# A change to a kernel

A Trainium2 kernel in raw Bass. Each change is traced through the code before it is run; then its result is given, and at the end why.

## The inputs

From the reference program:

~~~python
D_MODEL = 1024
BATCH = 1
SEQ = 512
DEPTH = 1
DEC_BATCH = 1
DEC_SEQ = 32
PAST_LEN = 1024
CHUNK = 64
LEFT_CHUNKS = 8
ATT_WINDOW = LEFT_CHUNKS * CHUNK
A_HEADS = 8
A_HEAD_DIM = 64
A_WIDTH = A_HEADS * A_HEAD_DIM
REL_CLIP = 128
R_HEADS = 4
R_KEY_DIM = 128
R_VAL_DIM = 128
R_WIDTH = R_HEADS * R_VAL_DIM
ROPE_BASE = 10000.0
D_FF = 4 * D_MODEL
NORM_EPS = 1e-6
GN_EPS = 1e-6
IN_SPLITS = (A_WIDTH, A_WIDTH, A_WIDTH, R_HEADS * R_KEY_DIM, R_HEADS * R_KEY_DIM, R_WIDTH, R_WIDTH, D_MODEL, D_MODEL)
IN_COLS = sum(IN_SPLITS)
IN_OFFSETS = tuple(int(o) for o in np.cumsum(IN_SPLITS)[:-1])
kernel_name = 'chunkband_relbias_attn_retention_hybrid_step'
_drawn_inputs = setup_inputs
def setup_inputs(seed: int = 0) -> dict:
    key = jax.random.key(seed)
    ks = jax.random.split(key, 18)
    def nrm(k, shape, scale):
        return scale * jax.random.normal(k, shape, jnp.float32)
    cache_len = min(ATT_WINDOW, PAST_LEN)
    return {
        'x_prompt': nrm(ks[0], (BATCH, SEQ, D_MODEL), 1.0),
        'x_sample': nrm(ks[1], (DEC_BATCH, DEC_SEQ, D_MODEL), 1.0),
        'cache_attn_k': nrm(ks[2], (DEPTH, DEC_BATCH, cache_len, A_HEADS, A_HEAD_DIM), 1.0),
        'cache_attn_v': nrm(ks[3], (DEPTH, DEC_BATCH, cache_len, A_HEADS, A_HEAD_DIM), 1.0),
        'state_retention': nrm(ks[4], (DEPTH, DEC_BATCH, R_HEADS, R_KEY_DIM, R_VAL_DIM), 1.0),
        'norm_mix_pre': 1.0 + nrm(ks[5], (DEPTH, D_MODEL), 0.05),
        'w_in': nrm(ks[6], (DEPTH, D_MODEL, IN_COLS), D_MODEL ** -0.5),
        'rel_bias_table': nrm(ks[7], (DEPTH, A_HEADS, 2 * REL_CLIP + 1), 0.5),
        'w_attn_out': nrm(ks[8], (DEPTH, A_WIDTH, D_MODEL), A_WIDTH ** -0.5),
        'w_ret_out': nrm(ks[9], (DEPTH, R_WIDTH, D_MODEL), R_WIDTH ** -0.5),
        'w_o': nrm(ks[10], (DEPTH, D_MODEL, D_MODEL), D_MODEL ** -0.5),
        'norm_mix_post': 1.0 + nrm(ks[11], (DEPTH, D_MODEL), 0.05),
        'norm_ffn_pre': 1.0 + nrm(ks[12], (DEPTH, D_MODEL), 0.05),
        'w_ff_up': nrm(ks[13], (DEPTH, D_MODEL, D_FF), D_MODEL ** -0.5),
        'w_ff_down': nrm(ks[14], (DEPTH, D_FF, D_MODEL), D_FF ** -0.5),
        'norm_ffn_post': 1.0 + nrm(ks[15], (DEPTH, D_MODEL), 0.05),
    }
def setup_inputs(seed=0):
    import zlib
    import numpy as np
    out = dict(_drawn_inputs(seed))
    spreads = {}
    factors = {}
    for name, (base, spread) in spreads.items():
        noise = np.random.default_rng([zlib.crc32(name.encode()), seed]).standard_normal(out[name].shape)
        drawn = base * np.exp(spread * noise) if base else spread * noise
        out[name] = jnp.asarray(drawn.astype(out[name].dtype))
    for name, factor in factors.items():
        out[name] = (out[name] * factor).astype(out[name].dtype)
    return out
~~~

## The kernel

This version passes the check below. Parts that the changes do not touch are left out, as marked.

~~~python
from contextlib import ExitStack
import concourse.bass as bass
import numpy as np
from concourse import mybir
D = 1024
P = 128
KT = D // P
SEQ, DEC = 512, 32
T = SEQ + DEC
HALF = T // 2
TILES = [(0, P), (P, P), (2 * P, P), (3 * P, P), (SEQ, DEC)]
AH, AD = 8, 64
PAIRS = AH // 2
CACHE = 512
RH, RD = 4, 128
# ... lines 16 to 18 left out
EPS = 1e-6
IN_COLS = 5632
D_FF = 4 * D
STAGE = 2 * P
RC = 136
NEG = -1.0e30
Z_AQ, Z_AK, Z_AV, Z_GATE, Z_SPARE, Z_RQ, Z_RK, Z_RV, Z_RG, Z_SLOTS = 0, 4, 8, 4, 12, 20, 24, 28, 32, 36
def shape_constants():
    f = np.float32
    ident = np.eye(P, dtype=f)
    flip = np.ascontiguousarray(ident[::-1])
# ... lines 30 to 35 left out
    rope = np.zeros((P, 2, T), f)
    rope[:half, 0] = rope[half:, 0] = cos
    rope[half:, 1] = -sin
    rope[:half, 1] = sin
    decay = np.zeros((P, RH, RC), f)
# ... lines 41 to 50 stand in the diff
class Order:
    def __init__(self, eng, sem):
        self.eng, self.sem, self.base, self.n = eng, sem, 0, 0
    def after(self, ins):
        ins.then_inc(self.sem, 1)
        self.n += 1
        self.eng.wait_ge(self.sem, self.base + self.n)
    def flatten(self):
        self.base, self.n = self.base + self.n, 0
    def body(self, i, per):
        self.start = self.base
        self.base, self.n, self.per = self.start + i * per, 0, per
    def leave(self, count):
        assert self.n == self.per, (self.n, self.per)
        self.base, self.n = self.start + count * self.per, 0
def build(nc, a, outs):
    fp, fr = mybir.dt.float32, mybir.dt.float32r
    ALU, ACT, AX = mybir.AluOpType, mybir.ActivationFunctionType, mybir.AxisListType
    ctx = ExitStack()
    with ctx:
        def sem(name):
            return ctx.enter_context(nc.semaphore(name))
# ... lines 73 to 76 left out
        def place(name, shape, dtype=fp, at=None):
            size = 4 * int(np.prod(shape[1:]))
            size += -size % 32
            where = top[0] if at is None else at
            if at is None:
                top[0] += size
                assert top[0] <= first + arena_bytes, (name, top[0] - first - arena_bytes)
            ends[name] = where + size
            return nc.alloc_sbuf_tensor_at(name, shape, dtype, offset=where)
        ends = {}
        xT = place("xT", [P, KT, T])
        act_hi = place("act_hi", [P, KT, T], fr)
        act_lo = place("act_lo", [P, KT, T], fr)
        w_raw = place("w_raw", [P, 2, KT, STAGE])
        w_hi = place("w_hi", [P, 2, KT, P], fr)
        w_lo = place("w_lo", [P, 2, KT, P], fr)
        rstd = place("rstd", [P, T])
        sqsum = place("sqsum", [P, T])
# ... lines 95 to 100 stand in the diff
        mid_hi = place("mid_hi", [P, KT, T], fr, at=z_at + 4 * T * Z_RQ)
        mid_lo = place("mid_lo", [P, KT, T], fr, at=z_at + 4 * T * (Z_RQ + KT))
        y_mix = place("y_mix", [P, KT, T], at=z_at + 4 * T * Z_GATE)
        y_ffn = place("y_ffn", [P, KT, T], at=z_at + 4 * T * (Z_GATE + KT))
        y_out = place("y_out", [P, 5, D], at=z_at + 4 * T * Z_RQ)
        x_nat = place("x_nat", [P, 5, D], at=z_at)
        hankel = place("hankel", [P, AH, 2 * P], at=z_at + 4 * T * Z_RQ)
# ... lines 108 to 116 stand in the diff
        v_cache = place("v_cache", [P, 4, P])
        q_pad = place("q_pad", [P, 2, T])
        k_pair = place("k_pair", [P, T])
# ... lines 120 to 124 left out
        att_nat = place("att_nat", [P, 5, P])
        neg_max = place("neg_max", [P, 8])
        row_sum = place("row_sum", [P, 8])
# ... lines 128 to 137 stand in the diff
        rope_a = place("rope_a", [P, T])
        rope_b = place("rope_b", [P, T])
        rk_nat = place("rk_nat", [P, 5, P])
# ... lines 141 to 156 left out
        relu = place("relu", [P, 2, T])
        relu2 = place("relu2", [P, 2, T])
        acc = [ctx.enter_context(nc.psum_tensor(f"acc{i}", [P, 2, 512], fp)) for i in range(2)]
# ... lines 160 to 174 stand in the diff
        scores_mm, max_ready, probs_ready = sem("scores_mm"), sem("max_ready"), sem("probs_ready")
# ... lines 176 to 182 stand in the diff
        ret_n_ready, ret_tr, retT_ready, state_out = sem("ret_n_ready"), sem("ret_tr"), sem("retT_ready"), sem("state_out")
        in_hi, in_lo, gates_ready, merge_ready, mid_hi_r, mid_lo_r = (
            sem("in_hi"), sem("in_lo"), sem("gates_ready"), sem("merge_ready"), sem("mid_hi_ready"), sem("mid_lo_ready"))
        sq_ready, sq_added = sem("sq_ready"), sem("sq_added")
        scaled_ready, x1_ready, h2_hi, h2_lo = sem("scaled_ready"), sem("x1_ready"), sem("h2_hi"), sem("h2_lo")
        relu2_ready, f_hi, f_lo = sem("relu2_ready"), sem("f_hi"), sem("f_lo")
# ... lines 189 to 195 stand in the diff
        def evacuated(eng, g, j):
            eng.wait_ge(acc_free, 4 * g + j + 3)
        w_in_v = a["w_in"].rearrange("(k p) n -> p k n", p=P)
# ... lines 199 to 209 left out
        def x_psum(t):
            n = TILES[t][1]
            if t in (0, 1):
                return acc[t][:].rearrange("p n (k c) -> p (n k) c", k=4)
            if t in (2, 3):
                return wk[:, 1024 * (t - 2):1024 * (t - 1)].rearrange("p (k c) -> p k c", k=KT)
            return acc[0][:, 0, 0:KT * n].rearrange("p (k c) -> p k c", k=KT)
# ... lines 217 to 219 left out
        def _(sp):
            for t, (s, n) in enumerate(TILES):
                src = a["x_prompt"][0, s:s + n, :] if t < 4 else a["x_sample"][0]
                sp.dma_start(x_nat[0:n, t, :], src).then_inc(x_in[t], 16)
            def load(buf, src_a, src_b, col):
                sp.dma_start(w_raw[:, buf, 0:4, :], src_a[:, :, bass.ds(col, STAGE)]).then_inc(w_in_sem[buf], 16)
                sp.dma_start(w_raw[:, buf, 4:8, :], src_b[:, :, bass.ds(col, STAGE)]).then_inc(w_in_sem[buf], 16)
            def load_body(g, src_a, src_b, col):
# ... lines 228 to 235 stand in the diff
                load_body(i + G_MERGE, w_ao_v, w_ro_v, 512 * i)
            with sp.Fori(0, 2) as i:
                load_body(i + G_WO, w_o_v[:, 0:4], w_o_v[:, 4:8], 512 * i)
# ... lines 239 to 244 left out
            for m in range(KT):
                sp.wait_ge(out_nat[m % 2], m // 2 + 1)
                cols = slice(P * m, P * m + P)
                sp.dma_start(outs["y_prompt"][0].rearrange("(t p) c -> p t c", p=P)[:, :, cols], y_out[:, 0:4, cols]).then_inc(y_stored, 16)
                sp.dma_start(outs["y_sample"][0][:, cols], y_out[0:DEC, 4, cols]).then_inc(y_stored, 16)
            sp.wait_ge(y_stored, 32 * KT)
        @block.gpsimd
# ... lines 252 to 262 stand in the diff
            pool.wait_ge(table_filled, 1)
# ... lines 264 to 285 stand in the diff
                    pool.wait_ge(sq_ready, k + 1)
                    ins = pool.tensor_tensor(sqsum[:], sqsum[:], sq[:, m % 2, :], ALU.add)
                    ins.then_inc(sq_added, 1)
                    pool.wait_ge(sq_added, k + 3)
# ... lines 290 to 296 stand in the diff
                pool.tensor_tensor(xT[:, m, :], xT[:, m, :], scaled[:, m % 2, :], ALU.add).then_inc(x1_ready, 1)
                pool.wait_ge(sq_ready, KT + m + 1)
                pool.tensor_tensor(sqsum[:], sqsum[:], sq[:, m % 2, :], ALU.add).then_inc(sq_added, 1)
                pool.wait_ge(sq_added, KT + m + 3)
            add_squares(3)
            for m in range(KT):
                pool.wait_ge(scaled_ready, KT + m + 1)
                pool.tensor_tensor(y_ffn[:, m, :], xT[:, m, :], scaled[:, m % 2, :], ALU.add).then_inc(outT_ready, 1)
        @block.scalar
        def _(act):
            order = Order(act, act_order)
            def split_hi(u, v, wait_load=None):
                if wait_load is not None:
                    act.wait_ge(w_in_sem[v // 2], wait_load)
                act.activation(w_hi[:, v % 2], w_raw[:, v // 2, :, P * (v % 2):P * (v % 2) + P], ACT.Copy).then_inc(hi_ready, 1)
            def split_ahead(g, j):
# ... lines 313 to 338 stand in the diff
            def exps(i, e):
                for k, t in enumerate(ORDER):
# ... lines 341 to 343 left out
                    act.activation(probs[0:n, P_COL[t]:P_COL[t] + WIDTH[t]], wk[0:n, S_COL[t]:S_COL[t] + WIDTH[t]],
                                   ACT.Exp, bias=neg_max[0:n, t:t + 1], accum_out=row_sum[0:n, t:t + 1]).then_inc(probs_ready, 1)
            def probsT_copy(i, e):
                act.wait_ge(pT_mm, 6 * i + 3 * e + 2)
                act.activation(probsT[:, 512:1024], wk[:, 512:1024], ACT.Copy).then_inc(pT_b, 1)
            def store_kv(i):
                for nat, ready, stored, name in ((k_nat, k_nat_ready, k_out, "new_k"), (v_nat, v_nat_ready, v_out, "new_v")):
# ... lines 351 to 353 left out
                    act.dma_start(outs[name + "_sample"][:, bass.ds(P * i, P)], nat[0:DEC, 4, :]).then_inc(stored, 16)
            with act.Fori(0, PAIRS) as i:
                g = i + G_RET
                act.wait_ge(attT_ready, i + 1)
# ... lines 358 to 361 left out
                act.wait_ge(v_out, 32 * i + 32)
                act.activation(v_nat[:, 0:4, :], wk[:, 1024:1536].rearrange("p (t c) -> p t c", t=4), ACT.Copy)
                act.activation(v_nat[0:DEC, 4, :], wk[0:DEC, 1536:1664], ACT.Copy).then_inc(v_nat_ready, 1)
# ... lines 365 to 367 left out
                probsT_copy(i, 0)
                split_ahead(g, 2)
# ... lines 370 to 379 stand in the diff
                act.activation(rv_nat[0:DEC, 4, :], wk[0:DEC, 1536:1664], ACT.Copy).then_inc(rv_nat_ready, 1)
                split_ahead(g, 1)
                act.wait_ge(ret_a_ready, i + 1)
                act.dma_start(outs["new_state_prompt"][bass.ds(i, 1)].rearrange("h d e -> (h d) e"), states[:, 3, :]).then_inc(state_out, 16)
                act.dma_start(outs["new_state_sample"][bass.ds(i, 1)].rearrange("h d e -> (h d) e"), state_new[:]).then_inc(state_out, 16)
# ... lines 385 to 387 left out
                act.activation(gn_std[0:DEC, 4:5], gn_std[0:DEC, 4:5], ACT.Sqrt).then_inc(gn_root, 1)
                split_ahead(g, 3)
            act.wait_ge(mm_done, 4 * G_MERGE)
            for k in range(KT):
                if k == 4:
                    act.wait_ge(retT_ready, RH + 1)
                if k == 0:
                    act.wait_ge(attT_ready, PAIRS + 1)
                act.activation(act_hi[:, k, :], z[:, k if k < 4 else Z_RQ + k - 4, :], ACT.Copy).then_inc(in_hi, 1)
# ... lines 397 to 450 left out
        def _(pe):
            def column_tile(g, j, hi, lo, kt=range(KT), dst=None, first_=True, last=True, before=None):
                dst = acc[j % 2] if dst is None else dst
                if first_:
                    pe.wait_ge(lo_ready, 4 * g + j + 1)
                    pe.wait_ge(acc_free, 4 * g + j + 1)
                ks = list(kt)
                for k in ks:
                    if before:
                        before(k)
                    for n in range(2):
                        cols = slice(HALF * n, HALF * n + HALF)
                        pe.matmul(dst[:, n, 0:HALF], w_hi[:, j % 2, k, :], hi[:, k, cols], start=(k == ks[0]), stop=False)
                    for n in range(2):
                        cols = slice(HALF * n, HALF * n + HALF)
                        pe.matmul(dst[:, n, 0:HALF], w_hi[:, j % 2, k, :], lo[:, k, cols], start=False, stop=False)
                    for n in range(2):
                        cols = slice(HALF * n, HALF * n + HALF)
                        ins = pe.matmul(dst[:, n, 0:HALF], w_lo[:, j % 2, k, :], hi[:, k, cols], start=False, stop=(k == ks[-1]))
                if last:
                    ins.then_inc(mm_done, 1)
# ... lines 472 to 478 stand in the diff
                    pe.wait_ge(x_copied, 1)
                ps = x_psum(t)
                for k in range(KT):
                    ins = tr(ps[:, k, :], x_nat[0:n, t, P * k:P * k + P])
                ins.then_inc(x_tr, 1)
            pe.wait_ge(cache_k_in, 16)
            pe.wait_ge(x_copied, 4)
            for p in range(PAIRS):
# ... lines 487 to 511 stand in the diff
                    q = q_pad[:, e, s:s + n]
                    if t < 4:
# ... lines 514 to 548 left out
                return ins
            with pe.Fori(0, PAIRS) as i:
# ... lines 551 to 556 stand in the diff
                column_tile(g, 1, act_hi, act_lo)
                pe.wait_ge(k_nat_ready, i + 1)
# ... lines 559 to 570 left out
                ins.then_inc(att_tr, 1)
            with pe.Fori(0, RH) as i:
# ... lines 573 to 578 stand in the diff
                to_natural(rv, 1024).then_inc(rkv_tr, 1)
                column_tile(g, 1, act_hi, act_lo)
# ... lines 581 to 603 left out
            pe.wait_ge(retT_ready, RH + 1)
# ... lines 605 to 610 left out
            with pe.Fori(0, 2) as i:
                for j in range(4):
                    def merge_split(k):
                        pe.wait_ge(mid_lo_r, k + 1)
# ... lines 615 to 623 stand in the diff
                with pe.Fori(0, 2) as i:
                    for j in range(4):
                        column_tile(G_FFN + 4 * c + i, j, act_hi, act_lo, before=h2_split if j == 0 else None)
                def hidden_split(k):
                    pe.wait_ge(f_lo, 8 * c + k + 3)
# ... lines 629 to 631 left out
            with pe.Fori(0, 3) as c:
                ffn(c, False)
# ... lines 634 to 639 stand in the diff
                    pe.wait_ge(rstd_ready, 4)
                else:
# ... lines 642 to 646 left out
        def _(dve):
            order = Order(dve, dve_order)
            def copy(out, in_):
                return dve.tensor_scalar(out, in_, 1.0, None, ALU.mult)
            def split_lo(u, v):
                dve.wait_ge(hi_ready, u + 1)
                dve.tensor_tensor(w_lo[:, v % 2], w_raw[:, v // 2, :, P * (v % 2):P * (v % 2) + P],
                                  w_hi[:, v % 2].bitcast(fp), ALU.subtract).then_inc(lo_ready, 1)
            def split_ahead(g, j):
                split_lo(4 * g + j + 2, (j + 2) % 4)
            def to_z(g, j, slot):
# ... lines 658 to 688 stand in the diff
                for group, tiles in enumerate(((3,), (2, 0), (1, 4))):
                    for t in tiles:
# ... lines 691 to 694 left out
                        ins = dve.tensor_tensor(near, near, bias[0:n, bass.ds(h, 1), b:b + w].rearrange("p a c -> p (a c)"), ALU.add)
# ... lines 696 to 700 left out
            def probsT_copies(i, e):
# ... lines 702 to 705 left out
                dve.tensor_copy(probsT[0:DEC, 1408:1440], wk[0:DEC, 1408:1440]).then_inc(pT_c, 1)
# ... lines 707 to 715 left out
            with dve.Fori(0, PAIRS) as i:
                g = i + G_RET
                order.body(i, 8)
                for e in range(2):
                    rows = slice(AD * e, AD * e + AD)
# ... lines 721 to 773 stand in the diff
                                  head_c[:, 0:P].unsqueeze(1).to_broadcast([P, 4, P]), ALU.mult)
                dve.tensor_tensor(ret_a[0:DEC, SEQ:T], wk[0:DEC, SEQ:T], head_c[0:DEC, 0:DEC], ALU.mult)
                order.after(dve.tensor_copy(states[:, 0, :], wk[:, 1024:1024 + RD]))
                for t in range(1, 4):
                    order.after(dve.scalar_tensor_tensor(states[:, t, :], states[:, t - 1, :], head_c[:, P + 3:P + 4],
                                                         wk[:, 1024 + RD * t:1024 + RD * t + RD], ALU.mult, ALU.add))
# ... lines 780 to 786 stand in the diff
                    ins = dve.bn_stats(gn_stats[0:n, t, :], ret_o[0:n, t, :])
                order.after(ins)
# ... lines 789 to 793 left out
                dve.tensor_scalar(gn_std[0:DEC, 4:5], gn_mv[0:DEC, 4, 1:2], EPS, None, ALU.add).then_inc(gn_var, 1)
                dve.wait_ge(gn_root, i + 1)
                dve.reciprocal(gn_rstd[:, 0:4], gn_std[:, 0:4])
                order.after(dve.reciprocal(gn_rstd[0:DEC, 4:5], gn_std[0:DEC, 4:5]))
                for t, (s, n) in enumerate(TILES):
# ... lines 799 to 807 stand in the diff
            for k in range(KT):
                dve.wait_ge(in_hi, k + 1)
                dve.tensor_tensor(act_lo[:, k, :], z[:, k if k < 4 else Z_RQ + k - 4, :], act_hi[:, k, :].bitcast(fp), ALU.subtract)\
                    .then_inc(in_lo, 1)
# ... lines 812 to 818 stand in the diff
                                      z[:, bass.ds(Z_GATE + m, 1), :].rearrange("p a (n c) -> p (a n) c", n=2), ALU.mult)
                    ins = dve.tensor_tensor(halves(part_b[:]), wk_halves[j % 2][:, :, 0:HALF],
                                            z[:, bass.ds(Z_GATE + KT + m, 1), :].rearrange("p a (n c) -> p (a n) c", n=2), ALU.mult)
# ... lines 822 to 836 stand in the diff
                dve.scalar_tensor_tensor(act_lo[:, m, :], xT[:, m, :], gains[:, 2, m:m + 1], act_hi[:, m, :].bitcast(fp),
                                         ALU.mult, ALU.subtract).then_inc(h2_lo, 1)
# ... lines 839 to 846 left out
            norm(2)
            def up(c, i):
# ... lines 849 to 867 stand in the diff
                    up(c, i)
                with dve.Fori(0, 2) as i:
# ... lines 870 to 876 left out
            def natural(m):
                dve.wait_ge(out_tr, m + 1)
                dve.tensor_copy(y_out[:, 0:4, P * m:P * m + P], out_psum(m)[:, 0:SEQ].rearrange("p (t c) -> p t c", t=4))
                dve.tensor_copy(y_out[0:DEC, 4, P * m:P * m + P], out_psum(m)[0:DEC, SEQ:5 * P]).then_inc(out_nat[0], 1)
# ... lines 881 to 918 left out
~~~

## The check

Each version is built for the chip and then run in the instruction-level simulator with its race detector on. The run must end, and the outputs must be finite and agree with the reference within bounds. A version can fail by a data race, a semaphore race, a deadlock, NaN or inf, wrong values, a read of memory that it has not written, or a refusal by the build. The simulator fills memory that was never written with NaN and refuses most reads of bytes that still belong to an earlier tile. The race detector takes semaphore waits and drains, with what follows from them, as order. Queue order serves between TensorE's matmuls and transposes, except in the row-tile case below; on another engine it does not order a compute instruction's write after an earlier compute instruction's read, whatever the distance. It also counts as data races, when nothing orders them, two engines on one PSUM bank and 32-partition quadrant, reads included; two matmuls from different row tiles of one tiling mode into one bank and quadrant; and two Pool instructions in which different Q7 cores both read or both write the same 16 partitions, the cores being counted from each operand's start partition. A wait on an engine's compute instruction covers its earlier compute instructions. Most reads of SBUF or PSUM bytes last written under another tensor's name are refused, padding included.

## Change 1, to the kernel above

~~~diff
--- before.py
+++ after.py
@@ -41,10 +41,11 @@
     t = np.arange(P)
     for h in range(RH):
         lg = np.log1p(-np.exp2(-5.0 - h))
-        decay[:, h, :P] = np.where(t[None, :] >= t[:, None], np.exp(-(t[:, None] + 1.0) * lg), 0.0)
+        key = RD ** -0.5
+        decay[:, h, :P] = np.where(t[None, :] >= t[:, None], key * np.exp(-(t[:, None] + 1.0) * lg), 0.0)
         decay[:, h, P] = np.exp((t + 1.0) * lg)
-        decay[:, h, P + 1] = np.exp((P - 1.0 - t) * lg)
-        decay[:DEC, h, P + 2] = np.exp((DEC - 1.0 - t[:DEC]) * lg)
+        decay[:, h, P + 1] = key * np.exp((P - 1.0 - t) * lg)
+        decay[:DEC, h, P + 2] = key * np.exp((DEC - 1.0 - t[:DEC]) * lg)
         decay[:, h, P + 3] = np.exp(P * lg)
         decay[:, h, P + 4] = np.exp(DEC * lg)
     return {"ident": ident, "flip": flip, "ones": np.ones((P, P), f), "rope": rope, "decay": decay}
@@ -95,6 +96,11 @@
         ident = place("ident_sb", [P, P])
         ones = place("ones_sb", [P, P])
         gains = place("gains_sb", [P, 4, KT])
+        tok_var = place("tok_var", [P, 8])
+        tok_rstd = place("tok_rstd", [P, 8])
+        rope = place("rope_sb", [P, 2, T])
+        decay = place("decay_sb", [P, RH, RC])
+        state_in = place("state_in", [P, RH, RD])
         z_at = top[0]
         z = place("z", [P, Z_SLOTS, T])
         work_at = top[0]
@@ -108,9 +114,9 @@
         k_cache = place("k_cache", [P, 4, AH * AD], at=ends["hankel"])
         table_row = place("table_row", [AH, 3 * P], at=ends["k_cache"])
         flip = place("flip_sb", [P, P], at=ends["table_row"])
-        xg = place("xg", [P, KT, P], at=ends["flip_sb"])
-        xsq = place("xsq", [P, KT, P], at=ends["xg"])
-        assert ends["x_nat"] <= z_at + 4 * T * Z_SPARE and ends["xsq"] <= work_at
+        xg = place("xg", [P, 2, KT, P], at=ends["flip_sb"])
+        x_waste = place("x_waste", [P, 2, D], at=ends["xg"])
+        assert ends["x_nat"] <= z_at + 4 * T * Z_SPARE and ends["x_waste"] <= work_at
         bias = place("bias", [P, AH, 2 * P], at=z_at + 4 * T * Z_SPARE)
         kcT = place("kcT", [P, PAIRS, CACHE], at=ends["bias"])
         assert ends["kcT"] <= z_at + 4 * T * Z_RQ
@@ -128,10 +134,8 @@
         row_inv = place("row_inv", [P, 8])
         att_end = top[0]
         top[0] = work_at
-        rope = place("rope_sb", [P, 2, T])
-        decay = place("decay_sb", [P, RH, RC])
         head_c = place("head_c", [P, RC])
-        state_in = place("state_in", [P, RH, RD])
+        gate_sig = place("gate_sig", [P, T])
         rq = place("rq", [P, T])
         rk = place("rk", [P, T])
         rv = place("rv", [P, T])
@@ -160,15 +164,16 @@
         wk = ctx.enter_context(nc.psum_tensor("wk", [P, 2048], fp))
         wk_halves = [wk[:, 1024 * i:1024 * i + 1024].rearrange("p (n c) -> p n c", n=2) for i in range(2)]
         table_ext = nc.dram_tensor("table_ext", (AH, 3 * P), fp, kind="Internal").ap()
-        const_in = sem("const_in")
+        ident_in, const_in = sem("ident_in"), sem("const_in")
         x_in = [sem(f"x_in{t}") for t in range(5)]
         w_in_sem = [sem("w_loaded0"), sem("w_loaded1")]
         cache_k_in, table_in, table_filled, table_out, hankel_in = (
             sem("cache_k_in"), sem("table_in"), sem("table_filled"), sem("table_out"), sem("hankel_in"))
-        x_tr, x_copied, xg_ready, x_hi, x_lo, x_sq, x_sum = (
-            sem("x_tr"), sem("x_copied"), sem("xg_ready"), sem("x_hi"), sem("x_lo"), sem("x_sq"), sem("x_sum"))
+        x_tr, x_copied, xg_ready, x_hi, x_lo, x_sum_act, x_sum_dve, var_clear = (
+            sem("x_tr"), sem("x_copied"), sem("xg_ready"), sem("x_hi"), sem("x_lo"), sem("x_sum_act"), sem("x_sum_dve"), sem("var_clear"))
         kc_tr, kc_ready, bias_mm, bias_ready = sem("kc_tr"), sem("kc_ready"), sem("bias_mm"), sem("bias_ready")
-        sum_mm, var_ready, std_ready, rstd_ready = sem("sum_mm"), sem("var_ready"), sem("std_ready"), sem("rstd_ready")
+        sum_mm, var_ready, std_ready, tok_rstd_ready, spread_mm, rstd_ready = (
+            sem("sum_mm"), sem("var_ready"), sem("std_ready"), sem("tok_rstd_ready"), sem("spread_mm"), sem("rstd_ready"))
         hi_ready, lo_ready, mm_done, acc_free = sem("hi_ready"), sem("lo_ready"), sem("mm_done"), sem("acc_free")
         dve_order, act_order, pool_order = sem("dve_order"), sem("act_order"), sem("pool_order")
         pair_ready, kv_tr, k_nat_ready, v_nat_ready = sem("pair_ready"), sem("kv_tr"), sem("k_nat_ready"), sem("v_nat_ready")
@@ -176,7 +181,7 @@
         pT_mm, pT_a, pT_b, pT_c = sem("pT_mm"), sem("pT_a"), sem("pT_b"), sem("pT_c")
         pv_mm, att_nat_ready, att_tr, attT_ready = sem("pv_mm"), sem("att_nat_ready"), sem("att_tr"), sem("attT_ready")
         k_out, v_out, v_cache_in = sem("k_out"), sem("v_out"), sem("v_cache_in")
-        ret_const_in, gate_sig = sem("ret_const_in"), sem("gate_sig")
+        ret_const_in, gate_sig_ready, swish_ready, rotated = sem("ret_const_in"), sem("gate_sig_ready"), sem("swish_ready"), sem("rotated")
         ret_ready, rkv_tr, rk_nat_ready, rv_nat_ready = sem("ret_ready"), sem("rkv_tr"), sem("rk_nat_ready"), sem("rv_nat_ready")
         ret_s_mm, ret_a_ready, ret_o_mm, gn_var, gn_root = (
             sem("ret_s_mm"), sem("ret_a_ready"), sem("ret_o_mm"), sem("gn_var"), sem("gn_root"))
@@ -189,7 +194,7 @@
         outT_ready, out_tr, y_stored, y_zero = sem("outT_ready"), sem("out_tr"), sem("y_stored"), sem("y_zero")
         out_nat = [sem("out_nat_even"), sem("out_nat_odd")]
         block = ctx.enter_context(nc.Block())
-        CREDITS = {k_out: 32, v_out: 32, state_out: 32, attT_ready: 1, retT_ready: 1, sq_added: 2, f_lo: 2, acc_free: 2}
+        CREDITS = {k_out: 32, v_out: 32, state_out: 32, attT_ready: 1, retT_ready: 1, ret_o_mm: 1, sq_added: 2, f_lo: 2, acc_free: 2}
         G_RET, G_GATE, G_MERGE, G_WO, G_FFN = 3, 7, 11, 13, 15
         def halves(ap):
             return ap.rearrange("p (n c) -> p n c", n=2)
@@ -228,8 +233,12 @@
                 for buf in range(2):
                     sp.wait_ge(lo_ready, 4 * g - 2 + 2 * buf)
                     load(buf, src_a, src_b, col + STAGE * buf)
-            for buf in range(2):
-                load(buf, w_in_v[:, 0:4], w_in_v[:, 4:8], STAGE * buf)
+            load(0, w_in_v[:, 0:4], w_in_v[:, 4:8], 0)
+            sp.dma_start(k_cache[:], a["cache_attn_k"].rearrange("(t p) c -> p t c", p=P)).then_inc(cache_k_in, 16)
+            load(1, w_in_v[:, 0:4], w_in_v[:, 4:8], STAGE)
+            sp.dma_start(rope[:], a["rope"]).then_inc(ret_const_in, 16)
+            sp.dma_start(decay[:], a["decay"]).then_inc(ret_const_in, 16)
+            sp.dma_start(state_in[:], a["state_retention"].rearrange("h d e -> d h e")).then_inc(ret_const_in, 16)
             with sp.Fori(1, G_MERGE) as g:
                 load_body(g, w_in_v[:, 0:4], w_in_v[:, 4:8], 512 * g)
             with sp.Fori(0, 2) as i:
@@ -252,11 +261,6 @@
         def _(pool):
             order = Order(pool, pool_order)
             pool.dma_start(table_row[:, 0:TABLE], a["rel_bias_table"]).then_inc(table_in, 16)
-            pool.dma_start(ident[:], a["ident"]).then_inc(const_in, 16)
-            pool.dma_start(ones[:], a["ones"]).then_inc(const_in, 16)
-            pool.dma_start(flip[:], a["flip"]).then_inc(const_in, 16)
-            pool.dma_start(gains[:], a["gains"]).then_inc(const_in, 16)
-            pool.dma_start(k_cache[:], a["cache_attn_k"].rearrange("(t p) c -> p t c", p=P)).then_inc(cache_k_in, 16)
             pool.wait_ge(table_in, 16)
             pool.tensor_copy(table_row[:, TABLE:3 * P],
                              table_row[:, TABLE - 1:TABLE].to_broadcast([AH, 3 * P - TABLE])).then_inc(table_filled, 1)
@@ -264,22 +268,34 @@
             pool.dma_start(table_ext, table_row[:]).then_inc(table_out, 16)
             pool.wait_ge(table_out, 16)
             pool.dma_start(hankel[:], bass.AP(table_ext.tensor, 1, [[1, P], [3 * P, AH], [1, 2 * P]])).then_inc(hankel_in, 16)
-            pool.wait_ge(const_in, 64)
-            for t, (s, n) in enumerate(TILES):
-                pool.wait_ge(x_copied, t + 1)
-                if t:
-                    pool.wait_ge(x_lo, t)
-                pool.tensor_tensor(xg[:, :, 0:n], xT[:, :, s:s + n],
-                                   gains[:, 0, :].unsqueeze(2).to_broadcast([P, KT, n]), ALU.mult).then_inc(xg_ready, 1)
+            pool.wait_ge(ret_const_in, 48)
+            pool.wait_ge(acc_free, 2 + 4 * G_GATE)
             pool.wait_ge(attT_ready, PAIRS + 1)
             pool.wait_ge(k_out, 32 * PAIRS + 32)
             pool.wait_ge(v_out, 32 * PAIRS + 32)
-            pool.dma_start(rope[:], a["rope"]).then_inc(ret_const_in, 16)
-            pool.dma_start(decay[:], a["decay"]).then_inc(ret_const_in, 16)
-            pool.dma_start(state_in[:], a["state_retention"].rearrange("h d e -> d h e")).then_inc(ret_const_in, 16)
+            def row(slot):
+                return z[:, bass.ds(slot, 1), :].rearrange("p a c -> p (a c)")
+            def rotary(out, slot):
+                order.after(pool.tensor_tensor(rope_a[:], row(slot), rope[:, 0, :], ALU.mult))
+                for to, frm in ((0, RD // 2), (RD // 2, 0)):
+                    ins = pool.tensor_tensor(rope_b[to:to + RD // 2, :],
+                                             z[frm:frm + RD // 2, bass.ds(slot, 1), :].rearrange("p a c -> p (a c)"),
+                                             rope[frm:frm + RD // 2, 1, :], ALU.mult)
+                    order.after(ins)
+                return pool.tensor_tensor(out[:], rope_a[:], rope_b[:], ALU.add)
+            with pool.Fori(0, RH) as i:
+                order.body(i, 7)
+                pool.wait_ge(ret_o_mm, i + 1)
+                order.after(rotary(rq, Z_RQ + i))
+                rotary(rk, Z_RK + i).then_inc(rotated, 1)
+                pool.wait_ge(rotated, i + 1)
+                pool.wait_ge(gate_sig_ready, i + 1)
+                pool.tensor_tensor(row(Z_RG + i), row(Z_RG + i), gate_sig[:], ALU.mult).then_inc(swish_ready, 1)
+            order.leave(RH)
             pool.wait_ge(state_out, 32 * RH + 32)
             def add_squares(norm):
-                pool.wait_ge(sum_mm, norm)
+                if norm > 1:
+                    pool.wait_ge(sum_mm, norm - 1)
                 order.after(pool.memset(sqsum[:], 0.0))
                 for m in range(KT):
                     k = KT * (norm - 1) + m
@@ -290,7 +306,7 @@
             pool.wait_ge(mid_lo_r, KT)
             pool.memset(y_ffn[:], 0.0).then_inc(y_zero, 1)
             add_squares(1)
-            pool.wait_ge(sum_mm, 2)
+            pool.wait_ge(sum_mm, 1)
             order.after(pool.memset(sqsum[:], 0.0))
             for m in range(KT):
                 pool.wait_ge(scaled_ready, m + 1)
@@ -313,26 +329,31 @@
                 act.wait_ge(mm_done, 4 * g + j + 1)
                 v = (j + 2) % 4
                 split_hi(4 * g + j + 2, v, {0: 32 * (g + 1), 2: 32 * (g + 2)}.get(j))
+            act.dma_start(ident[:], a["ident"]).then_inc(ident_in, 16)
+            act.dma_start(gains[:], a["gains"]).then_inc(const_in, 16)
+            act.dma_start(ones[:], a["ones"]).then_inc(const_in, 16)
+            act.dma_start(flip[:], a["flip"]).then_inc(const_in, 16)
             for counter, n in CREDITS.items():
                 act.sem_inc(counter, n)
             for t, (s, n) in enumerate(TILES):
+                if t == 0:
+                    act.wait_ge(var_clear, 1)
+                if t < 2:
+                    act.wait_ge(x_in[t], 16)
+                    act.activation(x_waste[0:n, 0, :], x_nat[0:n, t, :], ACT.Square, accum_out=tok_var[0:n, t:t + 1]).then_inc(x_sum_act, 1)
                 act.wait_ge(x_tr, t + 1)
-                ins = act.activation(xT[:, :, s:s + n], x_psum(t), ACT.Copy)
-                ins.then_inc(x_copied, 1)
-                act.wait_ge(x_copied, t + 1)
-                if t:
-                    act.wait_ge(x_sum, t)
-                act.activation(xsq[:, :, 0:n], xT[:, :, s:s + n], ACT.Square).then_inc(x_sq, 1)
+                act.activation(xT[:, :, s:s + n], x_psum(t), ACT.Copy).then_inc(x_copied, 1)
                 act.wait_ge(xg_ready, t + 1)
-                act.activation(act_hi[:, :, s:s + n], xg[:, :, 0:n], ACT.Copy).then_inc(x_hi, 1)
-            split_hi(0, 0, 32)
+                act.activation(act_hi[:, :, s:s + n], xg[:, t % 2, :, 0:n], ACT.Copy).then_inc(x_hi, 1)
+                if t == 3:
+                    split_hi(0, 0, 32)
             split_hi(1, 1)
+            def root(norm):
+                act.wait_ge(var_ready, norm + 1)
+                act.activation(tok_rstd[:, 0:5], tok_var[:, 0:5], ACT.Sqrt).then_inc(std_ready, 1)
+            root(0)
             act.wait_ge(kc_tr, 1)
             act.activation(kcT[:], wk[:].rearrange("p (a b) -> p a b", a=PAIRS), ACT.Copy).then_inc(kc_ready, 1)
-            def root(norm):
-                act.wait_ge(var_ready, norm + 1)
-                act.activation(rstd[:], rstd[:], ACT.Sqrt).then_inc(std_ready, 1)
-            root(0)
             with act.Fori(0, G_RET) as g:
                 for j in range(4):
                     split_ahead(g, j)
@@ -370,10 +391,13 @@
                 exps(i, 1)
                 probsT_copy(i, 1)
                 split_ahead(g, 3)
-            act.wait_ge(acc_free, 2 + 4 * G_GATE)
-            act.activation(z[:, Z_SPARE:Z_SPARE + 4, :], z[:, Z_RG:Z_RG + 4, :], ACT.Sigmoid).then_inc(gate_sig, 1)
+            act.wait_ge(attT_ready, PAIRS + 1)
+            act.wait_ge(k_out, 32 * PAIRS + 32)
+            act.wait_ge(v_out, 32 * PAIRS + 32)
             with act.Fori(0, RH) as i:
                 g = i + G_GATE
+                act.activation(gate_sig[:], z[:, bass.ds(Z_RG + i, 1), :].rearrange("p a c -> p (a c)"), ACT.Sigmoid)\
+                    .then_inc(gate_sig_ready, 1)
                 split_ahead(g, 0)
                 act.wait_ge(rkv_tr, i + 1)
                 act.activation(rv_nat[:, 0:4, :], wk[:, 1024:1536].rearrange("p (t c) -> p t c", t=4), ACT.Copy)
@@ -472,7 +496,7 @@
             def tr(out, in_):
                 n = in_.shape[0]
                 return pe.transpose(out, in_, ident[0:n, 0:n])
-            pe.wait_ge(const_in, 64)
+            pe.wait_ge(ident_in, 16)
             for t, (s, n) in enumerate(TILES):
                 pe.wait_ge(x_in[t], 16)
                 if t == 4:
@@ -487,25 +511,30 @@
                 for t in range(4):
                     ins = tr(wk[:, 512 * p + P * t:512 * p + P * t + P], k_cache[:, t, P * p:P * p + P])
             ins.then_inc(kc_tr, 1)
+            def feature_sum(norm):
+                for t, (s, n) in enumerate(TILES):
+                    ins = pe.matmul(wk[0:n, 1024 + t:1025 + t], sqsum[:, s:s + n], ones[:, 0:1], start=True, stop=True)
+                ins.then_inc(sum_mm, 1)
+            def spread(norm):
+                pe.wait_ge(tok_rstd_ready, norm + 1)
+                for t, (s, n) in enumerate(TILES):
+                    ins = pe.matmul(wk[:, s:s + n], tok_rstd[0:n, t:t + 1].to_broadcast([n, P]), ident[0:n, 0:n], start=True, stop=True)
+                ins.then_inc(spread_mm, 1)
+            pe.wait_ge(kc_ready, 1)
+            spread(0)
+            pe.wait_ge(x_copied, 5)
+            pe.wait_ge(x_lo, 5)
+            with pe.Fori(0, G_RET) as g:
+                for j in range(4):
+                    column_tile(g, j, act_hi, act_lo)
             pe.wait_ge(hankel_in, 16)
-            pe.wait_ge(kc_ready, 1)
+            pe.wait_ge(const_in, 48)
+            pe.wait_ge(rstd_ready, 1)
             for h in range(AH):
                 for b in range(2):
                     ins = pe.matmul(wk[:, 256 * h + P * b:256 * h + P * b + P], hankel[:, h, P * (1 - b):P * (1 - b) + P], flip[:],
                                     start=True, stop=True)
             ins.then_inc(bias_mm, 1)
-            def feature_sum(norm):
-                for n in range(2):
-                    ins = pe.matmul(wk_halves[0][:, n, 0:HALF], ones[:], sqsum[:, HALF * n:HALF * n + HALF], start=True, stop=True)
-                ins.then_inc(sum_mm, 1)
-            pe.wait_ge(bias_ready, 1)
-            pe.wait_ge(x_sum, 5)
-            feature_sum(0)
-            pe.wait_ge(x_copied, 5)
-            pe.wait_ge(x_lo, 5)
-            with pe.Fori(0, G_RET) as g:
-                for j in range(4):
-                    column_tile(g, j, act_hi, act_lo)
             def scores(i, e):
                 for t in ORDER:
                     s, n = TILES[t]
@@ -551,6 +580,7 @@
                 g = i + G_RET
                 column_tile(g, 0, act_hi, act_lo)
                 pe.wait_ge(pair_ready, i + 1)
+                pe.wait_ge(bias_ready, 1)
                 pe.wait_ge(attT_ready, i + 1)
                 to_natural(k_pair, 0)
                 to_natural(v_pair, 1024).then_inc(kv_tr, 1)
@@ -573,6 +603,7 @@
                 g = i + G_GATE
                 column_tile(g, 0, act_hi, act_lo)
                 pe.wait_ge(ret_ready, i + 1)
+                pe.wait_ge(rotated, i + 1)
                 pe.wait_ge(retT_ready, i + 1)
                 pe.wait_ge(attT_ready, PAIRS + 1)
                 to_natural(rk, 0)
@@ -615,9 +646,10 @@
                     column_tile(i + G_WO, j, mid_hi, mid_lo, before=merge_split if j == 0 else None)
             pe.wait_ge(sq_added, KT + 2)
             feature_sum(1)
+            spread(1)
             pe.wait_ge(sq_added, 2 * KT + 2)
-            pe.wait_ge(rstd_ready, 2)
             feature_sum(2)
+            spread(2)
             def ffn(c, last):
                 def h2_split(k):
                     pe.wait_ge(h2_lo, k + 1)
@@ -634,6 +666,7 @@
             ffn(3, True)
             pe.wait_ge(sq_added, 3 * KT + 2)
             feature_sum(3)
+            spread(3)
             for m in range(KT):
                 pe.wait_ge(outT_ready, m + 1)
                 if m < 2:
@@ -658,31 +691,49 @@
                 dve.wait_ge(mm_done, 4 * g + j + 1)
                 dve.tensor_tensor(z[:, bass.ds(slot, 1), :].rearrange("p a (n c) -> p (a n) c", n=2),
                                   acc[j % 2][:, :, 0:HALF], halves(rstd[:]), ALU.mult).then_inc(acc_free, 1)
+            dve.memset(tok_var[:], 1.0).then_inc(var_clear, 1)
+            dve.memset(q_pad[:], 0.0)
+            dve.wait_ge(const_in, 48)
+            dve.wait_ge(var_clear, 1)
             for t, (s, n) in enumerate(TILES):
-                dve.wait_ge(x_sq, t + 1)
-                dve.tensor_reduce(sqsum[:, s:s + n], xsq[:, :, 0:n].rearrange("p k c -> p c k"), AX.X, ALU.add).then_inc(x_sum, 1)
+                if t >= 2:
+                    dve.wait_ge(x_in[t], 16)
+                    dve.scalar_tensor_tensor(x_waste[0:n, 1, :], x_nat[0:n, t, :], 1.0, x_nat[0:n, t, :], ALU.mult, ALU.mult,
+                                             accum_out=tok_var[0:n, t:t + 1]).then_inc(x_sum_dve, 1)
+                dve.wait_ge(x_copied, t + 1)
+                dve.tensor_tensor(xg[:, t % 2, :, 0:n], xT[:, :, s:s + n],
+                                  gains[:, 0, :].unsqueeze(2).to_broadcast([P, KT, n]), ALU.mult).then_inc(xg_ready, 1)
                 dve.wait_ge(x_hi, t + 1)
-                dve.tensor_tensor(act_lo[:, :, s:s + n], xg[:, :, 0:n], act_hi[:, :, s:s + n].bitcast(fp), ALU.subtract)\
+                dve.tensor_tensor(act_lo[:, :, s:s + n], xg[:, t % 2, :, 0:n], act_hi[:, :, s:s + n].bitcast(fp), ALU.subtract)\
                     .then_inc(x_lo, 1)
-            split_lo(0, 0)
+                if t == 3:
+                    split_lo(0, 0)
             split_lo(1, 1)
-            dve.memset(q_pad[:], 0.0)
+            def norm(n):
+                if n:
+                    dve.wait_ge(sum_mm, n)
+                    dve.tensor_scalar(tok_var[:, 0:4], wk[:, 1024:1028], 1.0 / D, EPS, ALU.mult, ALU.add)
+                    dve.tensor_scalar(tok_var[0:DEC, 4:5], wk[0:DEC, 1028:1029], 1.0 / D, EPS, ALU.mult, ALU.add).then_inc(var_ready, 1)
+                else:
+                    dve.wait_ge(x_sum_act, 2)
+                    dve.wait_ge(x_sum_dve, 3)
+                    dve.tensor_scalar(tok_var[:, 0:5], tok_var[:, 0:5], 1.0 / D, EPS, ALU.mult, ALU.add).then_inc(var_ready, 1)
+                dve.wait_ge(std_ready, n + 1)
+                dve.reciprocal(tok_rstd[:, 0:5], tok_rstd[:, 0:5]).then_inc(tok_rstd_ready, 1)
+                dve.wait_ge(spread_mm, n + 1)
+                dve.tensor_copy(rstd[:], wk[:, 0:T]).then_inc(rstd_ready, 1)
+                dve.wait_ge(rstd_ready, n + 1)
+            norm(0)
+            order.flatten()
+            with dve.Fori(0, G_RET) as g:
+                for j in range(4):
+                    to_z(g, j, 4 * g + j)
+                    split_ahead(g, j)
             dve.wait_ge(bias_mm, 1)
             order.after(dve.tensor_tensor(bias[:], wk[:].rearrange("p (h c) -> p h c", h=AH),
                                           hankel[:, :, 2 * P - 1:2 * P].to_broadcast([P, AH, 2 * P]), ALU.subtract))
             dve.memset(bias[0:AD, :, P + AD:2 * P], NEG).then_inc(bias_ready, 1)
-            def norm(n):
-                dve.wait_ge(sum_mm, n + 1)
-                dve.tensor_scalar(halves(rstd[:]), wk_halves[0][:, :, 0:HALF], 1.0 / D, EPS, ALU.mult, ALU.add).then_inc(var_ready, 1)
-                dve.wait_ge(std_ready, n + 1)
-                dve.reciprocal(rstd[:], rstd[:]).then_inc(rstd_ready, 1)
-                dve.wait_ge(rstd_ready, n + 1)
-            norm(0)
             order.flatten()
-            with dve.Fori(0, G_RET) as g:
-                for j in range(4):
-                    split_ahead(g, j)
-                    to_z(g, j, 4 * g + j)
             def masked_max(i, e):
                 h = 2 * i + e
                 dve.wait_ge(scores_mm, h + 1)
@@ -721,53 +772,39 @@
                     dve.tensor_scalar(q_pad[rows, e, :], z[rows, bass.ds(i, 1), :].rearrange("p a c -> p (a c)"), AD ** -0.5, None, ALU.mult)
                 copy(k_pair[:], z[:, bass.ds(Z_AK + i, 1), :].rearrange("p a c -> p (a c)"))
                 copy(v_pair[:], z[:, bass.ds(Z_AV + i, 1), :].rearrange("p a c -> p (a c)")).then_inc(pair_ready, 1)
+                to_z(g, 0, Z_RQ + 4 * i)
                 split_ahead(g, 0)
-                to_z(g, 0, Z_RQ + 4 * i)
                 dve.wait_ge(kv_tr, i + 1)
                 dve.wait_ge(k_out, 32 * i + 32)
                 dve.tensor_copy(k_nat[:, 0:4, :], wk[:, 0:512].rearrange("p (t c) -> p t c", t=4))
                 dve.tensor_copy(k_nat[0:DEC, 4, :], wk[0:DEC, 512:640]).then_inc(k_nat_ready, 1)
+                to_z(g, 1, Z_RQ + 4 * i + 1)
                 split_ahead(g, 1)
-                to_z(g, 1, Z_RQ + 4 * i + 1)
                 masked_max(i, 0)
                 probsT_copies(i, 0)
                 att_to_natural(i, 0)
+                to_z(g, 2, Z_RQ + 4 * i + 2)
                 split_ahead(g, 2)
-                to_z(g, 2, Z_RQ + 4 * i + 2)
                 masked_max(i, 1)
                 probsT_copies(i, 1)
                 att_to_natural(i, 1)
                 dve.wait_ge(att_tr, i + 1)
                 copy(z[:, bass.ds(i, 1), :].rearrange("p a c -> p (a c)"), wk[:, 0:T]).then_inc(attT_ready, 1)
+                to_z(g, 3, Z_RQ + 4 * i + 3)
                 split_ahead(g, 3)
-                to_z(g, 3, Z_RQ + 4 * i + 3)
             order.leave(PAIRS)
-            dve.wait_ge(gate_sig, 1)
-            order.after(dve.tensor_tensor(z[:, Z_RG:Z_RG + 4, :], z[:, Z_RG:Z_RG + 4, :], z[:, Z_SPARE:Z_SPARE + 4, :], ALU.mult))
-            dve.wait_ge(ret_const_in, 48)
-            order.flatten()
-            def rotary(out, slot, scale):
-                src = z[:, bass.ds(slot, 1), :].rearrange("p a c -> p (a c)")
-                dve.scalar_tensor_tensor(rope_a[:], src, scale, rope[:, 0, :], ALU.mult, ALU.mult)
-                for to, frm in ((0, 64), (64, 0)):
-                    ins = dve.scalar_tensor_tensor(rope_b[to:to + 64, :], z[frm:frm + 64, bass.ds(slot, 1), :].rearrange("p a c -> p (a c)"),
-                                                   scale, rope[frm:frm + 64, 1, :], ALU.mult, ALU.mult)
-                order.after(ins)
-                order.after(dve.tensor_tensor(out[:], rope_a[:], rope_b[:], ALU.add))
             with dve.Fori(0, RH) as i:
                 g = i + G_GATE
-                order.body(i, 12)
+                order.body(i, 8)
                 copy(head_c[:], decay[:, bass.ds(i, 1), :].rearrange("p a c -> p (a c)"))
-                rotary(rq, Z_RQ + i, 1.0)
-                rotary(rk, Z_RK + i, float(np.float32(RD ** -0.5)))
                 copy(rv[:], z[:, bass.ds(Z_RV + i, 1), :].rearrange("p a c -> p (a c)")).then_inc(ret_ready, 1)
+                to_z(g, 0, Z_GATE + 4 * i)
                 split_ahead(g, 0)
-                to_z(g, 0, Z_GATE + 4 * i)
                 dve.wait_ge(rkv_tr, i + 1)
                 dve.tensor_scalar(rk_nat[:, 0:4, :], wk[:, 0:512].rearrange("p (t c) -> p t c", t=4), head_c[:, P + 1:P + 2], None, ALU.mult)
                 dve.tensor_scalar(rk_nat[0:DEC, 4, :], wk[0:DEC, 512:640], head_c[0:DEC, P + 2:P + 3], None, ALU.mult).then_inc(rk_nat_ready, 1)
+                to_z(g, 1, Z_GATE + 4 * i + 1)
                 split_ahead(g, 1)
-                to_z(g, 1, Z_GATE + 4 * i + 1)
                 dve.wait_ge(ret_s_mm, i + 1)
                 dve.wait_ge(state_out, 32 * i + 32)
                 dve.tensor_tensor(ret_a[:, 0:SEQ].rearrange("p (t c) -> p t c", t=4), wk[:, 0:SEQ].rearrange("p (t c) -> p t c", t=4),
@@ -780,7 +817,7 @@
                 dve.scalar_tensor_tensor(state_new[:], state_in[:, bass.ds(i, 1), :].rearrange("p a c -> p (a c)"), head_c[:, P + 4:P + 5],
                                          wk[:, 1536:1536 + RD], ALU.mult, ALU.add).then_inc(ret_a_ready, 1)
                 to_z(g, 2, Z_GATE + 4 * i + 2)
-                dve.wait_ge(ret_o_mm, i + 1)
+                dve.wait_ge(ret_o_mm, i + 2)
                 dve.tensor_scalar(ret_o[:, 0:4, :], wk[:, 0:SEQ].rearrange("p (t c) -> p t c", t=4), head_c[:, P:P + 1], None, ALU.mult)
                 order.after(dve.tensor_scalar(ret_o[0:DEC, 4, :], wk[0:DEC, SEQ:SEQ + RD], head_c[0:DEC, P:P + 1], None, ALU.mult))
                 for t, (s, n) in enumerate(TILES):
@@ -799,9 +836,10 @@
                     ins = dve.tensor_scalar(ret_n[0:n, t, :], ret_o[0:n, t, :], gn_mv[0:n, t, 0:1], gn_rstd[0:n, t:t + 1],
                                             ALU.subtract, ALU.mult)
                 ins.then_inc(ret_n_ready, 1)
+                to_z(g, 3, Z_GATE + 4 * i + 3)
                 split_ahead(g, 3)
-                to_z(g, 3, Z_GATE + 4 * i + 3)
                 dve.wait_ge(ret_tr, i + 1)
+                dve.wait_ge(swish_ready, i + 1)
                 dve.tensor_tensor(z[:, bass.ds(Z_RQ + i, 1), :].rearrange("p a c -> p (a c)"), wk[:, 1024:1024 + T],
                                   z[:, bass.ds(Z_RG + i, 1), :].rearrange("p a c -> p (a c)"), ALU.mult).then_inc(retT_ready, 1)
             order.leave(RH)
@@ -812,7 +850,6 @@
             with dve.Fori(0, 2) as i:
                 for j in range(4):
                     m = 4 * i + j
-                    split_ahead(i + G_MERGE, j)
                     dve.wait_ge(gates_ready, m + 1)
                     dve.wait_ge(mm_done, 4 * G_MERGE + m + 1)
                     dve.tensor_tensor(halves(part_a[:]), acc[j % 2][:, :, 0:HALF],
@@ -822,15 +859,16 @@
                     ins.then_inc(acc_free, 1)
                     evacuated(dve, i + G_MERGE, j)
                     dve.tensor_tensor(merged[:, j % 2, :], part_a[:], part_b[:], ALU.add).then_inc(merge_ready, 1)
+                    split_ahead(i + G_MERGE, j)
                     dve.wait_ge(mid_hi_r, m + 1)
                     dve.tensor_tensor(mid_lo[:, bass.ds(m, 1), :].rearrange("p a c -> p (a c)"), merged[:, j % 2, :],
                                       mid_hi[:, bass.ds(m, 1), :].rearrange("p a c -> p (a c)").bitcast(fp), ALU.subtract).then_inc(mid_lo_r, 1)
             with dve.Fori(0, 2) as i:
                 for j in range(4):
-                    split_ahead(i + G_WO, j)
                     dve.wait_ge(mm_done, 4 * (i + G_WO) + j + 1)
                     copy(y_mix[:, bass.ds(4 * i + j, 1), :].rearrange("p a (n c) -> p (a n) c", n=2),
                                     acc[j % 2][:, :, 0:HALF]).then_inc(acc_free, 1)
+                    split_ahead(i + G_WO, j)
             norm(1)
             def h2_low(m):
                 dve.wait_ge(h2_hi, m + 1)
@@ -849,19 +887,19 @@
                 for j in range(4):
                     g = G_FFN + 4 * c + i
                     k = 8 * c + 4 * i + j
-                    split_ahead(g, j)
                     dve.wait_ge(mm_done, 4 * g + j + 1)
                     dve.scalar_tensor_tensor(halves(relu[:, j % 2, :]), acc[j % 2][:, :, 0:HALF], 0.0, halves(rstd[:]),
                                              ALU.max, ALU.mult).then_inc(acc_free, 1)
+                    split_ahead(g, j)
                     dve.wait_ge(f_hi, k + 1)
                     dve.tensor_tensor(mid_lo[:, bass.ds(4 * i + j, 1), :].rearrange("p a c -> p (a c)"), relu2[:, j % 2, :],
                                       mid_hi[:, bass.ds(4 * i + j, 1), :].rearrange("p a c -> p (a c)").bitcast(fp), ALU.subtract).then_inc(f_lo, 1)
             def down_tile(g, j, m, ahead=True):
-                if ahead:
-                    split_ahead(g, j)
                 dve.wait_ge(mm_done, 4 * g + j + 1)
                 y = y_ffn[:, bass.ds(m, 1), :].rearrange("p a (n c) -> p (a n) c", n=2)
                 dve.tensor_tensor(y, y, acc[j % 2][:, :, 0:HALF], ALU.add).then_inc(acc_free, 1)
+                if ahead:
+                    split_ahead(g, j)
             dve.wait_ge(y_zero, 1)
             with dve.Fori(0, 3) as c:
                 with dve.Fori(0, 2) as i:
~~~

### Trace

1. The diff in order.
- shape_constants: the key scale moves into decay columns 0..P-1, P+1 and P+2.
- Places: tok_var, tok_rstd, rope, decay and state_in move before z. xg becomes [P,2,KT,P], x_waste replaces xsq, and gate_sig is new.
- Semaphores: ident_in, x_sum_act, x_sum_dve, var_clear, tok_rstd_ready, spread_mm, gate_sig_ready, swish_ready and rotated are new. ret_o_mm gets credit 1.
- SP: k_cache and the retention constants load early.
- Pool: the xg loop goes; rotary and the swish product arrive.
- ACT: constant loads, Square with accumulator, split_hi(0,0) at t==3, root on tok_rstd, sigmoid per head.
- PE: feature_sum to columns 1024..1028, new spread, bias matmuls after the projections.
- DVE: x loop, norm, bias after the loop, to_z before split_ahead, rotary removed.

2. Region space. x_nat takes 5*4096 = 20480 bytes from z_at; Z_SPARE starts at 12*2176 = 26112. hankel starts at z_at+20*2176 = 43520 and takes 8192, to 51712; k_cache 8192, to 59904; table_row 1536, to 61440; flip 512, to 61952; xg 8192, to 70144; x_waste 8192, to 78336. z ends at 36*2176 = 78336. The assert `ends["x_waste"] <= work_at` holds with equality, all sizes being multiples of 32.

3. Total space. The top before z grows by 32+32+4352+4*4*136 = 2176+2048 = 8640 bytes. The retention overlay loses 4352+2176+2048 = 8576 and gains 2176, so it shrinks by 6400. Whether the attention or the retention overlay bounds the arena stands in lines left out, so no exact total can be formed.

4. Do early projection writes hit live hankel, flip or k_cache? Groups 0..2 write `to_z(g, j, 4 * g + j)`, slots 0..11, ending at 26112 bytes. Hankel begins at slot 20, bias at slot 12: 8192 bytes to 34304, kcT 8192 to 42496, below 43520. Slots 0..9 overlie x_nat. Its readers are the PE transposes, ACT Square for t<2 and DVE for t>=2. DVE reaches to_z after norm(0), which waits `x_sum_act, 2`; mm_done follows PE's transposes. These close.

5. Group 3 writes slot Z_RQ+0 = 20 on hankel. DVE reads hankel in the bias operation, then `order.after`, before the memset and the loop. PE's hankel and flip reads end before bias_mm, waited by DVE. xg and x_waste begin at 61952, slot 28.5; their last readers are x_hi and x_lo work, and x_waste is written by ACT before x_sum_act. DVE's own x_waste write has x_sum_dve waited. k_cache readers precede kc_tr, which ACT waits before kc_ready, and PE's spread waits kc_ready. Pool's table_row DMA is finished at table_out.

6. The x loop. ACT at t<2 waits var_clear and x_in, then Square into x_waste plane 0. At t=1 plane 0 is written again by ACT with no explicit wait on x_sum_act 1. But ACT waits `xg_ready, 1` and x_tr in between, and xg_ready 1 from DVE follows x_copied 1, which ACT increments after the Square. A wait on an engine's compute instruction covers its earlier compute instructions, so Square 0 is ordered. On DVE, t=2..4 write plane 1 repeatedly; between them DVE waits x_hi(t+1), which follows xg_ready(t+1), a later DVE instruction. Closed.

7. xg double plane. DVE writes plane t%2 at t=2; ACT's read at t=0 is covered by x_hi 1. DVE's own act_lo read of plane 0 at t=0 must precede the write: between them, at t=1, xg_ready 2 follows x_lo 1 on DVE, and x_hi 2 is waited after. Closed. act_lo reads gate nothing else.

8. tok_var: DVE memset writes all 8 columns, waited by ACT at var_clear and by DVE itself. norm(0) reads [:,0:5], rows above 32 of column 4 being 1.0. ACT wrote columns 0,1 and DVE 2..4, all waited. root reads 0:5 after var_ready 1 and writes tok_rstd; DVE's in-place reciprocal follows std_ready. `tok_rstd_ready, norm+1` gates PE. For norm 1, columns 0..3 are written by an instruction with no increment, followed by one with var_ready; coverage of earlier ones suffices. The rest of column 4 still holds the finite value from norm 0. WAR of DVE's tok_var write on ACT's earlier read is covered by std_ready.

9. The spread matmul: lhsT = tok_rstd[0:n,t].to_broadcast([n,P]), rhs = ident[0:n,0:n]. out[m,c] = sum_k rstd[k]*ident[k,c] = rstd[c]; fp32 on both sides. Columns s..s+n: tiles 0..3 fill bank 0, tile 4 uses 512..543 in bank 1. Each group starts and stops alone. Row tile for the n=32 one: K=32 at partition 0 is a different row-tile size from K=128, but bank 1 has only that matmul. Do different row tiles meet in feature_sum? There K=128 throughout, with M=n outputs in bank 2, columns 1024..1028. M=32 against M=128 changes columns only. Closed.

10. PE before spread(0): `kc_ready, 1` covers ACT's wk reads. ACT does root(0) first, needing var_ready, which needs only x sums; DVE's split_lo(1,1) before it needs hi_ready 2, which ACT increments before root. split_hi(0,0,32) at t==3 waits w_in_sem[0] at 32, from SP's loads, both unconditional. ACT at t=3 runs split_hi before x_tr 5; DVE's split_lo(0,0) waits hi_ready 1. No cycle. PE's t==4 transposes wait `x_copied, 1` into acc[0], and ACT's xT copy of t=4 needs x_tr 5. Fine.

11. DVE order after norm(0): x_psum users of acc are finished via x_copied 5. to_z now precedes split_ahead. split_lo(4g+j+2) needs hi_ready from ACT after mm_done 4g+j+1, the same wait as to_z. PE needs lo_ready 4g+j+2, already there. No cycle. The write to w_lo[j%2] still lies after mm_done 4g+j+1, waited by to_z; where to_z precedes it directly this stands, and in up and down_tile as well.

12. Bias matmuls write wk all 2048 columns after rstd_ready 1, which covers DVE's rstd copy from wk. DVE reads wk after bias_mm; PE waits bias_ready before to_natural in wk. The `scores` path comes later. const_in 48 covers ones, gains, flip; feature_sum(1) comes later. ACT's first Fori does not touch wk. ident_in gates the transposes; gains reach DVE through const_in 48. Other consumers of ident by PE only.

13. Credits: ACT now starts four DMAs before sem_inc, with no wait between. ret_o_mm starts at 1, so DVE waits i+2 and Pool i+1. At i=0 Pool starts at once; at i=1 Pool waits for ret_o_mm 2, i.e. head 0's output matmuls done. Those read rq. The rk reads by to_natural and the score matmuls come earlier on PE. Hence rewriting rq and rk is ordered. PE's `rotated, i+1` orders the read: Pool incremented `rotary(rk)` after `order.after` on rq. Rotated 4 is not more than 4 in total. Is ACT's credit a second incrementer racing? Credit counters are incremented at the start by ACT; a wait of i+1=1 is met only by the credit unless PE's increment arrives first, yet PE's ret_o_mm needs rotated 1, after Pool's wait. DVE's wait of 2 needs both. The other credits follow the same pattern.

14. Pool order counts per body: rotary has 1+2 = 3 order.after calls, twice 6, plus rq's outer one = 7. It matches `order.body(i, 7)`. Pool order's n before: are there order.after calls between the start and the loop? Printed lines show none except in line 263-ish gaps, where table work is visible; body uses self.base and resets n to 0, so an earlier call without flatten would misalign. Line 263 is a wait gap between printed `table_filled` and the DMA, with no order call seen.

15. Rotary across Q7 cores: write rope_b[0:64] from z[64:128], rope[64:128]. Cores counted from each operand's start partition: output 0..63 and input 64..127. Each is waited by order.after. rope_a's write and the following first rope_b read of the same z rows: order.after waits between them. The final add rope_a+rope_b starts at 0; rk's rope_a write follows the rq add, waited. For rk's final add, `rotated` wait follows before the swish product. The swish product on row(Z_RG+i) reads and writes z at start 0, then the next trip's rotary reads z and rope at start 0 first: same core mapping. The preceding swish reads 0:128 and the next operation 0:128 with cores equal; the half-partition operation comes after order.after, which covers earlier ones. Closed. Pool touches SBUF only.

16. rope_a write of trip i+1 after trip i's reads: rotated waited. gate_sig: ACT's write at i+1 against Pool's read at i. ACT in trip i waits rkv_tr, ret_a_ready, then gn_var and `split_ahead(g, 3)`. Does any wait cover swish_ready i+1? DVE waits `swish_ready, i + 1` only after split_ahead(g,3), before retT_ready. ACT's split_ahead(g,3) waits mm_done 4g+4, and hi_ready; PE's column_tile(g,3) may precede retT. So in trip i+1, ACT's Sigmoid into gate_sig has no visible wait for Pool's read in trip i.

17. Could another chain order it? Pool's swish for i waits gate_sig_ready i+1 and follows rotated i+1. Of Pool's increments in trip i, PE's ret_o_mm depends on rotated i+1 only, which is before the swish on Pool. DVE's ret_n_ready and gn_var follow ret_o_mm; none follows swish. ACT's printed chain in the trip: rkv_tr, rv_nat, ret_a_ready, state DMAs, gn_var, mm_done. The mm_done 4g+4 depends on acc_free and lo_ready, whose last DVE instructions are to_z(g,1) and earlier split_ahead, all before DVE's swish wait of trip i. The added sigmoid stands first in the trip, with no wait before it. Lines 385 to 387 in ACT are unchanged and the swish_ready name is new, so they cannot wait on it; retT_ready i+1 there would cover only trip i-1. ACT's trip i+1 write can thus precede Pool's trip i read with nothing ordering the pair.

18. Does the actual timing matter? The detector takes only semaphore order. ACT writes gate_sig in trip 1; the Pool read in trip 0 precedes in time, but no wait exists on ACT. A credit on retT_ready of 1 with PE's `retT_ready, i + 1`: in trip i PE waits for trip i-1's retT, then to_natural and rkv_tr; ACT's rkv_tr wait comes after its Sigmoid, so it closes a pair two trips apart but not adjacent ones.

19. Also the sigmoid in trip i reads z slot Z_RG+i, written by DVE to_z groups 3..6: slot 32+i is written as `to_z(g, 3, Z_RQ+4*i+3)` at i=3, slot 35. ACT's waits: attT_ready PAIRS+1 covers DVE up to the copy, but slot 35's to_z comes after it. Previously `acc_free, 2 + 4 * G_GATE` stood here; it is removed. For i=3 slot 35 is read three trips later, after rkv_tr and ret_a_ready of trip 0, DVE instructions beyond it. Closed. Z_RG's slots 32..34 precede attT.

20. Weighed: most of the change closes by added waits. The remaining fault is gate_sig, one buffer, ACT writing trip i+1 over Pool's read of trip i with no covering semaphore. It is present on every schedule to the detector, and deadlock or value faults were not found. The forecast is a data race.

Verdict before the run: it fails with a data race (chance of passing: 14 in 100).

### Result

The version failed with a data race.

~~~text
RaceCondition: Single-core race (core 0)
WRITE(gate_sig_93) without proper synchronization with prior op READ(gate_sig_93) which is Pool instruction #18, but this WRITE is only synchronized with Pool instructions through #17.
Prior Instruction I-437 :  PL TensorTensor out=[dt.float32@z_65_set:R[Pool_tmp_444][[19584, 128], [1, 544]]] in=[dt.float32@z_65_set:R[Pool_tmp_444][[19584, 128], [1, 544]], dt.float32@gate_sig_93_set:[[544, 128], [1, 544]]] op=AluOpType.mult  update:S[swish_ready]++1
Current Instruction I-754 : ACT Activation out=[dt.float32@gate_sig_93_set:[[544, 128], [1, 544]]] in=[dt.float32@z_65_set:R[Activation_tmp_752][[19584, 128], [1, 544]], 0, 1, 0] func=ActivationFunctionType.Sigmoid  update:S[gate_sig_ready]++1
~~~

## Trying a fix

Step 17 found it: I-754 is the next trip's ACT Sigmoid write; I-437, Pool #18, is the swish read, with ACT synchronized only through #17. Separately from the message, DVE's decay copy lost its `ret_const_in` wait; the patch supplies both orders.

~~~diff
--- before.py
+++ after.py
@@ -195,5 +195,5 @@
         out_nat = [sem("out_nat_even"), sem("out_nat_odd")]
         block = ctx.enter_context(nc.Block())
-        CREDITS = {k_out: 32, v_out: 32, state_out: 32, attT_ready: 1, retT_ready: 1, ret_o_mm: 1, sq_added: 2, f_lo: 2, acc_free: 2}
+        CREDITS = {k_out: 32, v_out: 32, state_out: 32, attT_ready: 1, retT_ready: 1, ret_o_mm: 1, swish_ready: 1, sq_added: 2, f_lo: 2, acc_free: 2}
         G_RET, G_GATE, G_MERGE, G_WO, G_FFN = 3, 7, 11, 13, 15
         def halves(ap):
@@ -397,4 +397,5 @@
             with act.Fori(0, RH) as i:
                 g = i + G_GATE
+                act.wait_ge(swish_ready, i + 1)
                 act.activation(gate_sig[:], z[:, bass.ds(Z_RG + i, 1), :].rearrange("p a c -> p (a c)"), ACT.Sigmoid)\
                     .then_inc(gate_sig_ready, 1)
@@ -794,4 +795,5 @@
                 split_ahead(g, 3)
             order.leave(PAIRS)
+            dve.wait_ge(ret_const_in, 48)
             with dve.Fori(0, RH) as i:
                 g = i + G_GATE
@@ -840,5 +842,5 @@
                 split_ahead(g, 3)
                 dve.wait_ge(ret_tr, i + 1)
-                dve.wait_ge(swish_ready, i + 1)
+                dve.wait_ge(swish_ready, i + 2)
                 dve.tensor_tensor(z[:, bass.ds(Z_RQ + i, 1), :].rearrange("p a c -> p (a c)"), wk[:, 1024:1024 + T],
                                   z[:, bass.ds(Z_RG + i, 1), :].rearrange("p a c -> p (a c)"), ALU.mult).then_inc(retT_ready, 1)
~~~

With one credit, ACT's count i+1 means that i swish products are done, so trip i+1 overwrites `gate_sig` after Pool's read of trip i; DVE's i+2 counts its own head. Pool's product of trip i needs nothing of ACT's next trip, so no cycle forms. The three constant loads reach 48 without conditions. No space is added. A later fault in the reworked norms or in left-out lines remains the main risk; passing is likelier than not. Chance of passing: 77 in 100.

The patched version passed the check.

The pass confirms that the return wait on `swish_ready` closes the race; the patched version was not run on a chip. It cures the fault and gives up the overlap of a head's sigmoid with Pool's previous product. The failing run reported nothing on `decay`, so the check may not need DVE's `ret_const_in` wait, though no printed DVE wait counts that load.

## Why change 1 failed

A write needs an order after every earlier read of the same bytes by another engine, which the check takes from semaphore waits and drains, with what follows from them; the rule comes from the check's text and the message. Before the change, one Sigmoid wrote all four heads into slots of their own from `Z_SPARE`, ahead of the loop, and DVE read them after `dve.wait_ge(gate_sig, 1)`. No head wrote over another's values, so no return wait was needed.

A chip is exposed too. The Trainium skill's architecture overview calls unsynchronised concurrent access by independent engines a real hazard, and a late Pool read would gate head i with head i+1's sigmoid.

The trace in hindsight. The forecast was right, and for the real cause: steps 16 and 17 decided it. Recounted, the `acc_free` and `lo_ready` waits behind `mm_done` 4g+4 do need only `to_z(g, 1)` and `split_ahead(g, 1)` of DVE.

Step 1 is false in that `tok_var` and `tok_rstd` "move before z": both are new. Step 16 is false in "and hi_ready": ACT's `split_ahead` waits for `mm_done` and, for j of 0 and 2, a load; it only increments `hi_ready`. Step 14 is false in "line 263-ish gaps": that line is printed, `pool.wait_ge(table_filled, 1)`, with no order call. Step 7 is false in "act_lo reads gate nothing else": the instructions that make these reads increment `x_lo`, and PE waits for it at 5. Step 17 is false in counting `gn_var` in "ACT's printed chain": no ACT wait on it is printed. Step 18 is too narrow in "The detector takes only semaphore order": it takes drains too, and queue order between TensorE's matmuls and transposes, except in the row-tile case. Step 19 is false in "groups 3..6: slot 32+i": group 6 alone writes slots 32 to 35, since 20 + 4*3 = 32. None of these slips touches the verdict.

The trace also passes over the removed `dve.wait_ge(ret_const_in, 48)`. DVE still reads `decay` at the head of each retention trip, and the only printed wait on that load is now Pool's. No run reported it. On a chip the order to rely on is the load's own completion count, which the patched version waits for.

Steps 16 and 17 leaned on unprinted ACT and PE lines; the message settles that no cover lay there. Step 3 left the space total open; the build accepted it.

To carry over. When a per-trip temporary passes from one engine to another inside a loop, look for the return wait on the writer before it next writes the same bytes. A wait on the reader's result by a third engine helps only if that engine's later signal reaches the writer in time.
